# A change to a kernel

A Trainium2 kernel in raw Bass. Each change is traced through the code before it is run; then its result is given, and at the end why.

## The inputs

From the reference program:

~~~python
D_MODEL = 1024
BATCH = 1
SEQ = 256
DEPTH = 2
DEC_BATCH = 8
DEC_SEQ = 1
PAST_LEN = 1024
PAGE_SIZE = 128
HEAD_DIM = 128
ROPE_THETA = 500000.0
EPS = 1e-6
QBLK = 128
NEG = -1e30
N_EVEN = (DEPTH + 1) // 2
N_ODD = DEPTH // 2
A_HEADS = 4
A_QK_DIM = HEAD_DIM // 2
A_WIDTH = A_HEADS * HEAD_DIM
B_HEADS = 4
B_WIDTH = B_HEADS * HEAD_DIM
IDX_HEADS = 4
IDX_DIM = 64
IDX_TOPK = 256
C_HEADS = 4
C_WIDTH = C_HEADS * HEAD_DIM
CMP_BLK = 32
CMP_STRIDE = 16
CMP_HIDDEN = 256
SEL_BLK = 64
N_SEL = 16
C_WINDOW = 512
FORCE_BONUS = 1e4
D_PAIRS = ((128, 1), (512, 4), (2048, 16))
D_HEADS = 4
D_WIDTH = D_HEADS * HEAD_DIM
EVEN_SPLITS = (A_WIDTH, A_WIDTH, A_WIDTH, A_WIDTH, B_WIDTH, HEAD_DIM, HEAD_DIM, B_WIDTH, IDX_HEADS * IDX_DIM, IDX_DIM, IDX_HEADS)
E_EVEN = sum(EVEN_SPLITS)
ODD_SPLITS = (C_WIDTH, HEAD_DIM, HEAD_DIM, HEAD_DIM, HEAD_DIM, HEAD_DIM, HEAD_DIM, 3 * C_HEADS, C_WIDTH) + (D_WIDTH,) * (3 * len(D_PAIRS)) + (D_WIDTH,)
E_ODD = sum(ODD_SPLITS)
~~~

The reference program's inputs, by name, type and shape:

~~~text
x_prompt: float32 [1, 256, 1024]
x_sample: float32 [8, 1, 1024]
cache_a_k: float32 [1, 80, 128, 4, 2, 64]
cache_a_v: float32 [1, 80, 128, 4, 128]
cache_b_k: float32 [1, 80, 128, 128]
cache_b_v: float32 [1, 80, 128, 128]
cache_b_idx: float32 [1, 80, 128, 64]
cache_c_cmp_k: float32 [1, 80, 128, 128]
cache_c_cmp_v: float32 [1, 80, 128, 128]
cache_c_sel_k: float32 [1, 80, 128, 128]
cache_c_sel_v: float32 [1, 80, 128, 128]
state_c_win_k: float32 [1, 8, 512, 128]
state_c_win_v: float32 [1, 8, 512, 128]
state_d_k0: float32 [1, 8, 128, 4, 128]
state_d_v0: float32 [1, 8, 128, 4, 128]
state_d_k1: float32 [1, 8, 512, 4, 128]
state_d_v1: float32 [1, 8, 512, 4, 128]
state_d_k2: float32 [1, 8, 1024, 4, 128]
state_d_v2: float32 [1, 8, 1024, 4, 128]
page_table: int32 [8, 8]
pre_norm: float32 [2, 1024]
post_norm: float32 [2, 1024]
w_in_even: float32 [1, 1024, 3652]
w_out_even: float32 [1, 1024, 1024]
diff_lambda: float32 [1, 4, 64]
w_in_odd: float32 [1, 1024, 6924]
w_out_odd: float32 [1, 1024, 1024]
cmp_pos: float32 [1, 2, 32, 128]
cmp_w1: float32 [1, 2, 32, 128, 256]
cmp_w2: float32 [1, 2, 256, 128]
~~~

## The kernel

This version passes the check below. Parts that the changes do not touch are left out, as marked.

~~~python
import math
from contextlib import ExitStack
import numpy as np
import concourse.bass as bass
from concourse import mybir
F32 = mybir.dt.float32
I32 = mybir.dt.int32
ALU = mybir.AluOpType
ACT = mybir.ActivationFunctionType
AX = mybir.AxisListType
D = 1024
KT = D // 128
HD = 128
H = 4
NB = 8
# ... lines 16 to 33 left out
CB, CS, CH = 32, 16, 256
NC_S, NC_P = 63, 15
NSEL = 17
WIN = 512
TOPK_P, TOPK_S = 64, 256
# ... lines 39 to 97 left out
        self.full, self.free, self.view, self.banks = full, free, view, banks
        self.made = self.read = 0
    def claim(self, k=1):
        at = self.made % self.banks
        self.made += k
        self.filling = self.view[:, at * 512:(at + k) * 512]
        return max(0, self.made - self.banks)
    def arrive(self, k=1):
        at = self.read % self.banks
        self.read += k
        self.reading = self.view[:, at * 512:(at + k) * 512]
        return self.read
def ap(view, *dims, at=0):
    return bass.AP(view.tensor, view.offset + at, [list(view.ap[0])] + [list(d) for d in dims])
def build(nc, ins, outs):
    ctx = ExitStack()
    with ctx:
# ... lines 115 to 117 left out
        def sem(name):
            if name not in sems:
                sems[name] = ctx.enter_context(nc.semaphore(name))
            return sems[name]
# ... lines 122 to 125 left out
        ring = sb("ring", [128, SLOTS * SLOT])
        Z = sb("Z", [128, 3 * E_ODD])
# ... lines 128 to 142 left out
        PT = sb("PT", [128, 768])
        BM = sb("BM", [128, 384])
# ... lines 145 to 148 left out
        posT = sb("posT", [128, 64])
        W2 = sb("W2", [128, 2, 2, HD])
        bias1 = sb("bias1", [128, 2, 2])
# ... lines 152 to 163 left out
        T = Ring(sem("T_full"), sem("T_free"), psum[:, 0:1024], 2)
        S = Ring(sem("S_full"), sem("S_free"), psum[:, 1024:2048], 2)
        P = Ring(sem("P_full"), sem("P_free"), psum[:, 2048:3072], 2)
        O = Ring(sem("O_full"), sem("O_free"), psum[:, 3072:4096], 2)
        items, place, released = [], {}, {}
        def item(name, queue, parts):
            place[name] = (len(items) % SLOTS, None)
            items.append((name, queue, parts))
# ... lines 172 to 178 left out
        def weights(kind, l, w, cs):
            for c, n in cs:
                src = w[0].rearrange("(k p) n -> p k n", p=128)[:, :, c:c + n]
                item(f"{kind}{l}_{c}", "sp", [("w", src, n)])
        def gathered(name, cache, cols, per_slot):
# ... lines 184 to 193 stand in the diff
        for i, c in enumerate(chunks(0)):
# ... lines 195 to 206 stand in the diff
        weights("wout", 0, w_out[0], [(0, 512), (512, 512)])
# ... lines 208 to 215 stand in the diff
            item(n + "_0", "sp", [("full", ins[w][0].rearrange("b (p r) d -> p b (r d)", r=4))])
        for kv in "kv":
            for g, (_, d) in enumerate(PAIRS):
                src = ins[f"state_d_{kv}{g}"][0].rearrange("b (n j) h e -> n j b (h e)", j=d)[:, 0]
                item(f"d{kv}_{g}", "sp", [("rows", src, DN[g])])
        weights("wout", 1, w_out[1], [(0, 512), (512, 512)])
        order = {n: i for i, (n, _, _) in enumerate(items)}
        arrival, arrived = {}, {}
        for i, (n, queue, parts) in enumerate(items):
            s = f"slot_{'loaded' if queue == 'sp' else 'gathered'}{i % SLOTS}"
            arrived[s] = arrived.get(s, 0) + 16 * len(parts)
            arrival[n] = (sem(s), arrived[s])
        def slot_of(name):
            s = order[name] % SLOTS
            return ring[:, s * SLOT:(s + 1) * SLOT]
        level, seen, marks, latest = {}, {}, {}, [None, 0]
        def count(s, by=1):
            level[s.name] = level.get(s.name, 0) + by
            latest[:] = [s, level[s.name]]
            return level[s.name]
        def due(who, name, k=1):
            seen[who, name] = seen.get((who, name), 0) + k
            return seen[who, name]
        def mark(name, s, value):
            marks[name] = (s, value)
        def release(name, s, value):
            released[name] = (s, value)
# ... lines 243 to 245 left out
        rowsT = Z[:, R0:R0 + 8208]
        Y = [Z[:, R0 + t * D:R0 + (t + 1) * D] for t in range(3)]
        kc_rows = Z[:, R0 + 8208:R0 + 8208 + 1024]
        hid = xT[:, :, :].rearrange("p k c -> p (k c)")[:, 0:1024]
        hid2 = xT[:, :, :].rearrange("p k c -> p (k c)")[:, 1024:2048]
        kept_keys = SM[:, :, :].rearrange("p a c -> p (a c)")[0:8, 512:1536]
        preps, units = {0: [], 1: []}, {0: [], 1: []}
# ... lines 253 to 325 left out
        def stream(eng, i, name, parts):
# ... lines 327 to 329 left out
            for part in parts:
                if part[0] == "w":
                    _, src, n = part
                    eng.dma_start(ap(slot[:, 0:1], [n, KT], [1, n]), src).then_inc(arrived, 16)
                elif part[0] == "full":
                    _, src = part
                    a, b = src.shape[1:]
                    eng.dma_start(ap(slot[:, 0:1], [b, a], [1, b]), src).then_inc(arrived, 16)
                elif part[0] == "rows":
                    _, src, n = part
# ... lines 340 to 383 left out
        for name, n in [(f"d_{kv}{g}", 512) for g in range(3) for kv in "kv"] + [("c_win_k", 128), ("c_win_v", 128)]:
            src, dst = ins["state_" + name], outs["s_" + name]
            old, new = src.shape[2], dst.shape[2]
            kept = new - 1
            for b in range(NB):
                m = kept * n // 16
                MOVES.append((bass.AP(dst.tensor, dst.offset + b * new * n, [[m, 16], [1, m]]),
                              bass.AP(src.tensor, src.offset + (b * old + old - kept) * n, [[m, 16], [1, m]])))
        block = ctx.enter_context(nc.Block())
        @block.tensor
        def _(pe):
            mm = nc.tensor.matmul
# ... lines 396 to 434 stand in the diff
                for _ in range(n):
                    if next(steps, "end") == "end":
                        break
            def second(kv, hid, step, nb, n):
# ... lines 439 to 464 left out
            def decode_rows(w, n):
                pe.wait_ge(P.free, P.claim())
                out = P.filling
                for k in range(KT):
                    g = 32 * (k % 4)
                    last = mm(out[g:g + 32, 0:n], xTs[:, k, :], w[:, k * n:(k + 1) * n], start=k < 4, stop=k >= 4)
                last.then_inc(P.full, 1)
            def decode_sum(n):
                pe.wait_ge(sem("partials"), due("pe", "partials"))
# ... lines 474 to 480 stand in the diff
                    w = slot_of(f"win{l}_{c}")
# ... lines 482 to 487 stand in the diff
                    between(i)
                decode_sum(cs[-1][1])
            def project_out(l, tile_done):
                ws = []
                for c in (0, 512):
                    pe.wait_ge(*arrival[f"wout{l}_{c}"])
# ... lines 494 to 524 left out
            def output(u, n):
# ... lines 526 to 535 left out
                pe.wait_ge(T.free, T.made)
# ... lines 537 to 545 left out
            def attention(l, us, n0, between):
                for i in range(len(us) + 1):
                    for p in preps[l]:
                        if p["at"] == FIRST_UNIT[n0] + i and i < len(us):
                            do_prep(l, p)
# ... lines 551 to 557 stand in the diff
                for j in (0, 1):
# ... lines 559 to 570 left out
                pe.wait_ge(T.free, T.made)
# ... lines 572 to 581 left out
            def dec_query(z, q, w, k, wk):
# ... lines 583 to 589 left out
                pe.wait_ge(T.free, T.made)
            def dec_own_key(w):
# ... lines 592 to 598 stand in the diff
                    pe.wait_ge(sem("dec_mask"), due("pe", "dec_mask"))
                    for half in range(2):
                        mm(out[0:32, half * 512:(half + 1) * 512], C("e32", 8),
                           SR[0:8, half * 512:(half + 1) * 512], start=True, stop=False)
                jobs = [(b, half) for b in range(NB) for half in range(tiles // 4)]
                filled = [None] * len(jobs)
                for i in range(len(jobs) + 1):
                    if i < len(jobs):
                        b, half = jobs[i]
                        pe.wait_ge(*arrival[f"{name}_{b // per_slot}"])
                        slot = slot_of(f"{name}_{b // per_slot}")
                        pe.wait_ge(T.free, T.claim())
                        tp = T.filling
                        for j in range(4):
                            c = (b % per_slot) * tiles * w + (half * 4 + j) * w
                            last = tr(tp[0:w, j * 128:(j + 1) * 128], slot[:, c:c + w])
                        last.then_inc(T.full, 1)
                        filled[i] = T.made
# ... lines 617 to 622 stand in the diff
                                  KTs[0:w, (i - 1) % 2, :], start=b == 0 and not masked, stop=b == NB - 1)
                        if i < len(jobs):
                            last.then_inc(sem("keys_used"), 1)
                last.then_inc(S.full, 2)
            def dec_probs_T(rows, tiles):
# ... lines 628 to 644 left out
            def dec_values(name, per_slot, tiles, z, v):
# ... lines 646 to 655 left out
                mm(out[0:32, 0:HD], PNT[0:8, 0, 0:32], z[0:8, v:v + HD], start=False, stop=True).then_inc(O.full, 1)
# ... lines 657 to 659 left out
            def dec_shared(z, name, per_slot, tiles, q, k, v, masked, new_query, vper):
                if new_query:
                    dec_query(z, q, HD, k, HD)
                else:
# ... lines 664 to 666 left out
                    pe.wait_ge(T.free, T.made)
                dec_own_key(HD)
                dec_scores(name + "k", per_slot, tiles, HD, masked)
# ... lines 670 to 677 stand in the diff
                        b, rq = i // 2, i % 2
                        pe.wait_ge(T.free, T.claim())
                        tp = T.filling
                        for j in range(4):
                            c = b * 1024 + (rq * 4 + j) * 128
                            last = tr(tp[:, j * 128:(j + 1) * 128], slot[:, c:c + 128])
                        last.then_inc(T.full, 1)
                    release(f"rows{kv}_{half}", T.full, T.made)
                pe.wait_ge(T.free, T.made)
            def broadcast_query(zs, q, b):
                pe.wait_ge(O.free, O.claim())
                out = O.filling
                mm(out[:, :], ap(C("one8", 8)[:, b:b + 1], [0, 128]), zs[0:8, q:q + 512],
                   start=True, stop=True).then_inc(O.full, 1)
# ... lines 692 to 698 left out
            for l in (0, 1):
                z, zs = zt[l], zt[l][2]
                if l == 0:
                    def between(i):
                        if i == 2:
                            pe.wait_ge(sem("own_a"), due("pe", "own_a"))
                            pe.wait_ge(O.free, O.claim())
# ... lines 706 to 714 stand in the diff
                    pe.wait_ge(O.free, O.claim())
# ... lines 716 to 725 stand in the diff
                    for half in range(2):
                        last = mm(out[0:8, half * 512:(half + 1) * 512], small[0:32, 16:24],
# ... lines 728 to 730 left out
                    out = O.filling
# ... lines 732 to 746 stand in the diff
                        tp = T.filling
                        for j in range(4):
# ... lines 749 to 763 stand in the diff
                    pe.wait_ge(sem("pd_pairs"), due("pe", "pd_pairs"))
                    pe.wait_ge(O.free, O.claim())
                    out = O.filling
                    for b in range(NB):
                        pe.wait_ge(*arrival[f"av_{b}"])
# ... lines 769 to 773 left out
                        release(f"av_{b}", sem("av_used"), b + 1)
# ... lines 775 to 780 left out
                    mm(out[0:32, 0:1], C("e32", 8), small[0:8, 50:51], start=True, stop=True).then_inc(O.full, 1)
                    dec_shared(zs, "b", 4, 8, EVEN["qb"], EVEN["kb"], EVEN["vb"], True, True, 4)
                else:
                    def between(i):
                        if i != CMP_AT:
                            return
                        pe.wait_ge(P.free, P.made - 2)
                        pe.wait_ge(T.free, T.claim())
                        tp = T.filling
                        for j in range(4):
                            c = ODD["kcr"] if j < 2 else ODD["vcr"]
                            last = tr(tp[:, j * 128:(j + 1) * 128], z[j % 2][:, c:c + 128])
                        last.then_inc(T.full, 1)
                        pe.wait_ge(T.free, T.made)
                        for kv in range(2):
                            folded(kv, "w1p", lambda r: ap(QK[:, 5, kv * 256 + r:kv * 256 + r + 1], [CS, NC_P]), NC_P)
                            release(f"w1p{kv}_0", P.full, P.made)
                            release(f"w1p{kv}_1", P.full, P.made)
                            second(kv, BM[:, 0:80], 16, 1, NC_P)
                        pe.wait_ge(sem("kcp_roped"), due("pe", "kcp_roped"))
                        pe.wait_ge(T.free, T.claim())
                        tp = T.filling
# ... lines 803 to 809 stand in the diff
                    for b in range(NB):
                        last = mm(out[0:32, 0:NC_S], QD[:, b, :], kcT[:, b, 0:NC_S], start=b == 0, stop=b == NB - 1)
# ... lines 812 to 846 left out
                    for g in range(3):
# ... lines 848 to 855 left out
                        if g < 2:
                            last.then_inc(sem("dv_used"), 1)
                            release(f"dv_{g}", sem("dv_used"), g + 1)
# ... lines 859 to 864 left out
                pe.wait_ge(T.free, T.made)
# ... lines 866 to 869 left out
                if l == 0:
                    to_xT(1, "xn", lambda t, k: PD[:, k * 128:(k + 1) * 128], 2)
                    pe.wait_ge(T.free, T.made)
        @block.scalar
# ... lines 874 to 891 stand in the diff
                copy(PT[:, 0:n], pp[:, 0:n]).then_inc(P.free, 1)
                eng.wait_ge(P.free, count(P.free))
# ... lines 894 to 911 stand in the diff
                    .then_inc(sem("squares"), 1)
# ... lines 913 to 916 left out
            def to_xT(t):
                n = TOK[t][1]
                for half in range(2):
# ... lines 920 to 925 left out
                    copy(dst, ap(tp[:, 0:1], [128, 4], [1, n])).then_inc(T.free, 1)
                    eng.wait_ge(T.free, count(T.free))
            def rows_out(dst, n):
                eng.wait_ge(P.full, P.arrive())
                pp = P.reading
# ... lines 931 to 943 left out
            def project(l, between):
                cs = chunks(l)
                z = zt[l]
                for i in range(len(cs) + 1):
                    if i < len(cs):
                        c, n = cs[i]
                        rows_out(z[0][:, c:c + n], n)
                    if i:
                        cp, np_ = cs[i - 1]
                        rows_out(z[2][0:8, cp:cp + np_], np_)
                        mark(("z", l, i - 1), *latest)
                    if i < len(cs):
                        rows_out(z[1][:, c:c + n], n)
                        partials(n)
                    if i:
                        for name in GATES[l].get(i - 1, ()):
                            gate(l, name)
                    if i < len(cs):
                        between(i)
# ... lines 963 to 980 left out
            def exps(u, n):
                eng.wait_ge(*marks[("s", n)])
                nk = u["nk"]
                for m in range(u["maps"]):
                    x = SM[:, n % 2, m * nk:(m + 1) * nk]
                    signal, by = (sem("exp_a" if u["kind"] == "a" else "probs"), 1) if m == u["maps"] - 1 else (sem("act_chain"), 1)
                    act(x, x, ACT.Exp, scale=-1.0, bias=stat[:, (n % 2) * 4 + m:(n % 2) * 4 + m + 1],
                        accum_out=stat[:, 64 + (n % 4) * 4 + m:65 + (n % 4) * 4 + m]).then_inc(signal, by)
                    eng.wait_ge(signal, count(signal, by))
            def probs_T(u, n):
                blocks = u["pmaps"] * u["kt"]
                for i0 in range(0, blocks, 4):
# ... lines 993 to 995 left out
                    if i0 == 0 and n:
# ... lines 997 to 1008 stand in the diff
            def dec_query(w, with_key, dense=True):
                eng.wait_ge(T.full, T.arrive())
                tp = T.reading
                copy(ap(QD[0:w, 0, 0:1], [36, NB], [1, H]), ap(tp[0:w, 0:1], [1, NB], [8, H]))\
                    .then_inc(sem("act_chain"), 1)
                eng.wait_ge(sem("act_chain"), count(sem("act_chain")))
                signal, by = (sem("act_chain"), 1) if with_key else (T.free, 1)
                copy(ap(QF[0:w, 0:1], [4, NB], [1, H]), ap(tp[0:w, 0:1], [1, NB], [8, H])).then_inc(signal, by)
                eng.wait_ge(signal, count(signal, by))
                if with_key:
                    copy(KN[0:w, :], tp[0:w, 32:40]).then_inc(T.free, 1)
                    eng.wait_ge(T.free, count(T.free))
            def dec_scores(tiles, w):
                n = NB * tiles // 4
                base = seen.get(("act", "keys_used"), 0)
                for i in range(n):
                    eng.wait_ge(T.full, T.arrive())
                    tp = T.reading
                    if i >= 2:
                        eng.wait_ge(sem("keys_used"), base + i - 1)
                    copy(KTs[0:w, i % 2, :], tp[0:w, :]).then_inc(T.free, 1)
                    eng.wait_ge(T.free, count(T.free))
                seen["act", "keys_used"] = base + n - 1
# ... lines 1032 to 1043 left out
            def dec_new(rows, n, s):
                eng.wait_ge(T.full, T.arrive())
                tp = T.reading
                copy(PNT[:, 0:n, 0:rows], ap(tp[0:8, 0:1], [rows, n], [1, rows])).then_inc(T.free, 1)
# ... lines 1048 to 1050 left out
            def dec_shared(tiles, n, new_query):
                if new_query:
                    dec_query(HD, True)
                else:
                    eng.wait_ge(T.full, T.arrive())
                    tp = T.reading
                    copy(KN[:, :], tp[:, 0:8]).then_inc(T.free, 1)
                    eng.wait_ge(T.free, count(T.free))
                dec_scores(tiles, HD)
# ... lines 1060 to 1067 stand in the diff
                        copy(ap(rowsT[:, b * 1024 + rq * 4:b * 1024 + rq * 4 + 1], [1, 4], [8, 128]),
                             ap(tp[:, 0:1], [128, 4], [1, 128])).then_inc(T.free, 1)
                        eng.wait_ge(T.free, count(T.free))
# ... lines 1071 to 1074 left out
            copy(posT[:, :], tp[:, 0:64]).then_inc(T.free, 1)
# ... lines 1076 to 1082 left out
            cache_rows(0)
            for l in (0, 1):
                z, zs = zt[l], zt[l][2]
                if l == 1:
                    eng.wait_ge(sem("out0"), 16 * len(OUTS0))
# ... lines 1088 to 1096 stand in the diff
                        w = 512 if j < 2 else 256
                        if j == 0:
# ... lines 1099 to 1109 stand in the diff
                        copy(kcT[:, half * 4:half * 4 + 4, 0:NC_S],
                             ap(tp[:, 0:1], [128, 4], [1, NC_S])).then_inc(T.free, 1)
# ... lines 1112 to 1118 stand in the diff
                    tp = T.reading
                    copy(SA[:, :], tp[:, :]).then_inc(T.free, 1)
# ... lines 1121 to 1123 left out
                else:
                    def between(i):
                        if i != CMP_AT:
                            return
                        eng.wait_ge(T.full, T.arrive())
                        tp = T.reading
                        copy(QK[:, 5, :], tp[:, :]).then_inc(T.free, 1)
# ... lines 1131 to 1137 stand in the diff
                                act(x, x, ACT.Tanh, scale=GELU_C).then_inc(signal, by)
                                eng.wait_ge(signal, count(signal, by))
                        eng.wait_ge(T.full, T.arrive())
                        tp = T.reading
                        copy(kcTp[:, 0:NC_P], tp[:, 0:NC_P]).then_inc(T.free, 1)
                        eng.wait_ge(T.free, count(T.free))
# ... lines 1144 to 1150 left out
                    copy(ap(PD[0:NC_S, 0:1], [36, NB], [1, H]), ap(tp[0:NC_S, 0:1], [4, NB], [1, H]))\
                        .then_inc(sem("act_chain"), 1)
                    eng.wait_ge(sem("act_chain"), count(sem("act_chain")))
# ... lines 1154 to 1165 left out
                    for g in range(3):
                        n = DN[g]
                        signal, by = (T.free, 1) if g == 2 else (sem("act_chain"), 1)
# ... lines 1169 to 1176 left out
                            .then_inc(sem("act_chain"), 1)
                        eng.wait_ge(sem("act_chain"), count(sem("act_chain")))
# ... lines 1179 to 1196 left out
        def _(eng):
# ... lines 1198 to 1217 left out
                eng.wait_ge(sem("hid"), due("dve", "hid"))
# ... lines 1219 to 1225 left out
                eng.sem_inc(sem("gelu_in"), 1)
                count(sem("gelu_in"))
# ... lines 1228 to 1281 left out
            def score_a(b):
                eng.wait_ge(*arrival[f"ak_{b}"])
                slot = slot_of(f"ak_{b}")
                eng.wait_ge(O.full, O.arrive())
                o = O.reading
                kv3 = ap(slot[:, 0:1], [512, ROWS], [1, 512])
                tt(kv3, kv3, ap(o[:, 0:1], [0, ROWS], [1, 512]), mul).then_inc(O.free, 1)
                eng.wait_ge(O.free, count(O.free))
                V.tensor_reduce(ap(SA[:, b * 8:b * 8 + 1], [64, ROWS], [1, 8]),
                                ap(slot[:, 0:1], [512, ROWS], [64, 8], [1, 64]), AX.X, add)\
                    .then_inc(sem("dve_chain"), 1)
                eng.wait_ge(sem("dve_chain"), count(sem("dve_chain")))
                release(f"ak_{b}", *latest)
            def soft(u, n):
# ... lines 1296 to 1300 left out
                step = 512 if u["kind"] == "a" else nk
                for m in range(u["maps"]):
                    signal, by = (S.free, u["banks"]) if m == u["maps"] - 1 else (sem("dve_chain"), 1)
# ... lines 1304 to 1359 left out
            def attention(l, us, n0, between=lambda: None):
                for i in range(len(us) + 2):
                    if i < len(us):
                        soft(us[i], n0 + i)
                        between()
                    if 1 <= i <= len(us) and us[i - 1]["kind"] == "a":
                        combine(us[i - 1], n0 + i - 1)
                    if i >= 2:
                        finish(us[i - 2], n0 + i - 2, l)
# ... lines 1369 to 1375 left out
            def fill(steps, n=1000):
                for _ in range(n):
                    if next(steps, "end") == "end":
                        break
# ... lines 1380 to 1407 left out
            def head_rows(kind, wide):
                eng.wait_ge(O.full, O.arrive())
                o = O.reading
                src = ap(o[0:32, 0:1], [128 if wide else 0, H], [1, 128])
# ... lines 1412 to 1488 left out
            for l in (0, 1):
                z, zs = zt[l], zt[l][2]
                n_chunks = len(chunks(l))
                for i in range(n_chunks):
# ... lines 1493 to 1497 left out
                    if l == 0 and i == 1:
                        tt(RT[0:8, 0:256], zs[0:8, 0:256], zs[0:8, 512:768], mul).then_inc(sem("dve_chain"), 1)
# ... lines 1500 to 1503 left out
                        tt(RT[0:8, 0:256], zs[0:8, 256:512], zs[0:8, 768:1024], mul).then_inc(sem("dve_chain"), 1)
# ... lines 1505 to 1510 left out
                        V.tensor_tensor_reduce(out=small[0:64, 0:8], in0=o[0:64, 0:8], in1=C("hm64", 64), scale=1.0,
# ... lines 1512 to 1519 stand in the diff
                        for kv in range(2):
# ... lines 1521 to 1523 left out
                            if kv == 0:
                                V.tensor_copy(BM[0:NC_P, 128:256], s[0:NC_P, 0:128]).then_inc(S.free, 2)
                                eng.wait_ge(S.free, count(S.free, 2))
                                rope(BM[0:NC_P, 128:129], 1, HD, 16, C("ropecp", NC_P))
                            else:
                                V.tensor_copy(VCp[0:NC_P, :], s[0:NC_P, 0:128]).then_inc(S.free, 2)
# ... lines 1530 to 1535 left out
                if l == 0:
# ... lines 1537 to 1541 left out
                        .then_inc(O.free, 1)
# ... lines 1543 to 1548 stand in the diff
                       0.0, None, ALU.max).then_inc(S.free, 2)
# ... lines 1550 to 1557 stand in the diff
                    s = S.reading
# ... lines 1559 to 1565 left out
                    filler = topk(work, TOPK_S, small[0:8, 52:60])
                    attention(0, units[0][0:8], 0, lambda: fill(filler, 2))
                    for t in (0, 1):
                        nk = 128 * (t + 1)
                        acc = SM[:, t, 0:nk]
                        for j in (0, 1):
                            eng.wait_ge(S.full, S.arrive())
                            s = S.reading
                            for i in (0, 1):
                                w = z[t][:, EVEN["wi"] + 2 * j + i:EVEN["wi"] + 2 * j + i + 1]
                                dst = acc if j + i == 0 else SM[:, t, 256:256 + nk]
                                signal, by = (S.free, 1) if i else (sem("dve_chain"), 1)
# ... lines 1578 to 1848 left out
def kernel(**inputs):
# ... lines 1850 to 1852 left out
    arrays, ins, outs = {}, {}, {}
# ... lines 1854 to 1856 left out
        ins[name] = nc.dram_tensor(f"in_{name}", a.shape, mybir.dt.from_np(a.dtype), kind="ExternalInput").ap()
    shapes = out_shapes()
    for name, shape in shapes:
        outs[name] = nc.dram_tensor(f"out_{name}", shape, F32, kind="ExternalOutput").ap()
# ... lines 1861 to 1863 left out
~~~

## The check

Each version is built for the chip and then run in the instruction-level simulator with its race detector on. The run must end, and the outputs must be finite and agree with the reference within bounds. A version can fail by a data race, a semaphore race, a deadlock, NaN or inf, wrong values, a read of memory that it has not written, or a refusal by the build. The simulator fills memory that was never written with NaN and refuses most reads of bytes that still belong to an earlier tile.

## Change 1, to the kernel above

~~~diff
--- before.py
+++ after.py
@@ -184,10 +184,9 @@
             for s in range(0, NB, per_slot):
                 item(f"{name}_{s // per_slot}", "pool",
                      [("gather", cache, b, (b - s) * ROWS * cols, ROWS * cols) for b in range(s, s + per_slot)])
-        def w1(tag, kv):
-            for half in range(2):
-                src = ins["cmp_w1"][0, kv, half * 16:half * 16 + 16].rearrange("r d h -> d r h")
-                item(f"{tag}{kv}_{half}", "sp", [("full", src)])
+        def w1(tag, kv, half):
+            src = ins["cmp_w1"][0, kv, half * 16:half * 16 + 16].rearrange("r d h -> d r h")
+            item(f"{tag}{kv}_{half}", "sp", [("full", src)])
         gathered("rows0", ins["cache_c_cmp_k"], HD, 4)
         def gathered_one(name, cache, b):
             item(f"{name}_{b}", "pool", [("gather", cache, b, 0, ROWS * 512)])
@@ -195,12 +194,14 @@
             weights("win", 0, w_in[0], [c])
             if i >= 2:
                 gathered_one("ak", ins["cache_a_k"], i - 2)
+        gathered_one("ak", ins["cache_a_k"], 6)
+        w1("w1s", 0, 0)
         gathered("idx", ins["cache_b_idx"], 64, 8)
-        gathered_one("ak", ins["cache_a_k"], 6)
         gathered_one("ak", ins["cache_a_k"], 7)
-        w1("w1s", 0)
+        w1("w1s", 0, 1)
         gathered("rows1", ins["cache_c_cmp_v"], HD, 4)
-        w1("w1s", 1)
+        w1("w1s", 1, 0)
+        w1("w1s", 1, 1)
         gathered("av", ins["cache_a_v"], 512, 1)
         gathered("bk", ins["cache_b_k"], HD, 4)
         gathered("bv", ins["cache_b_v"], HD, 4)
@@ -208,8 +209,9 @@
         for i, c in enumerate(chunks(1)):
             weights("win", 1, w_in[1], [c])
             if i == CMP_AT:
-                w1("w1p", 0)
-                w1("w1p", 1)
+                for kv in range(2):
+                    for half in range(2):
+                        w1("w1p", kv, half)
         gathered("ck", ins["cache_c_sel_k"], HD, 4)
         gathered("cv", ins["cache_c_sel_v"], HD, 4)
         for n, w in (("wk", "state_c_win_k"), ("wv", "state_c_win_v")):
@@ -396,39 +398,40 @@
             def tr(out, in_):
                 n = in_.shape[0]
                 return nc.tensor.transpose(out, in_, C("ident", n)[:, 0:n])
-            def folded(kv, tag, lhs, m):
-                pe.wait_ge(*arrival[f"{tag}{kv}_0"])
-                a = slot_of(f"{tag}{kv}_0")
-                pe.wait_ge(*arrival[f"{tag}{kv}_1"])
-                b = slot_of(f"{tag}{kv}_1")
-                pe.wait_ge(P.free, P.claim())
-                out = P.filling
-                for r in range(CB):
+            def folded(kv, tag, lhs, m, rs=range(CB)):
+                pe.wait_ge(T.free, T.claim())
+                out = T.filling
+                for r in rs:
+                    if r % 16 == 0:
+                        pe.wait_ge(*arrival[f"{tag}{kv}_{r // 16}"])
+                        w = slot_of(f"{tag}{kv}_{r // 16}")
                     g = 32 * (r % 4)
-                    last = mm(out[g:g + m, 0:CH], lhs(r), (a if r < 16 else b)[:, (r % 16) * CH:(r % 16 + 1) * CH],
-                              start=r < 4, stop=r >= CB - 4)
-                last.then_inc(P.full, 1)
+                    last = mm(out[g:g + m, 0:CH], lhs(r), w[:, (r % 16) * CH:(r % 16 + 1) * CH],
+                              start=r < rs[0] + 4, stop=r > rs[-1] - 4)
+                last.then_inc(T.full, 1)
                 pe.wait_ge(sem("hid_partials"), due("pe", "hid_partials"))
-                pe.wait_ge(P.free, P.claim())
-                out = P.filling
+                pe.wait_ge(T.free, T.claim())
+                out = T.filling
                 for h in range(2):
                     last = mm(out[:, h * 16:h * 16 + m], PT[:, 512 + h * 128:512 + (h + 1) * 128], C("fold")[:, 0:m],
                               start=True, stop=True)
-                last.then_inc(P.full, 1)
+                last.then_inc(T.full, 1)
             def compress(kv):
-                pe.wait_ge(*arrival[f"w1s{kv}_0"])
-                a = slot_of(f"w1s{kv}_0")
-                pe.wait_ge(*arrival[f"w1s{kv}_1"])
-                b = slot_of(f"w1s{kv}_1")
-                for h in range(2):
-                    pe.wait_ge(P.free, P.claim())
-                    hp = P.filling
-                    for r in range(CB):
-                        w = (a if r < 16 else b)[:, (r % 16) * CH + h * 128:(r % 16) * CH + h * 128 + 128]
-                        last = mm(hp[:, 0:512], w, ap(rowsT[:, r:r + 1], [CS, 512]), start=r == 0, stop=r == CB - 1)
-                        if r == CB - 1:
-                            last.then_inc(P.full, 1)
-                            release(f"w1s{kv}_0", P.full, P.made)
+                pe.wait_ge(P.free, P.claim(2))
+                out = P.filling
+                for r in range(CB):
+                    if r % 16 == 0:
+                        pe.wait_ge(*arrival[f"w1s{kv}_{r // 16}"])
+                        w = slot_of(f"w1s{kv}_{r // 16}")
+                    for h in range(2):
+                        last = mm(out[:, h * 512:(h + 1) * 512],
+                                  w[:, (r % 16) * CH + h * 128:(r % 16) * CH + h * 128 + 128],
+                                  ap(rowsT[:, r:r + 1], [CS, 512]), start=r == 0, stop=r == CB - 1)
+                        if r == 15 and h == 1:
+                            last.then_inc(sem("w1_used"), 1)
+                            release(f"w1s{kv}_0", sem("w1_used"), kv + 1)
+                        if r == CB - 1 and h == 1:
+                            last.then_inc(P.full, 2)
                             release(f"w1s{kv}_1", P.full, P.made)
                         yield
             def fill(steps, n=1000):
@@ -474,7 +477,7 @@
                 pe.wait_ge(P.free, P.claim())
                 out = P.filling
                 mm(out[0:8, 0:n], C("fold")[:, 0:8], PT[:, 0:n], start=True, stop=True).then_inc(P.full, 1)
-            def project(l, between):
+            def project(l, between, halfway=lambda i: None):
                 cs = chunks(l)
                 for i, (c, n) in enumerate(cs):
                     pe.wait_ge(*arrival[f"win{l}_{c}"])
@@ -482,6 +485,7 @@
                     prompt_rows(0, w, n)
                     if i:
                         decode_sum(cs[i - 1][1])
+                        halfway(i)
                     prompt_rows(1, w, n)
                     decode_rows(w, n)
                     release(f"win{l}_{c}", P.full, P.made)
@@ -551,7 +555,7 @@
                     if i < len(us):
                         scores(us[i], n0 + i)
                     if i:
-                        between()
+                        between(i)
                         output(us[i - 1], n0 + i - 1)
             def index_prompt():
                 z = zt[0]
@@ -592,7 +596,7 @@
                 pe.wait_ge(O.free, O.claim())
                 out = O.filling
                 mm(out[0:32, 0:8], QF[0:w, :], KN[0:w, :], start=True, stop=True).then_inc(O.full, 1)
-            def dec_scores(name, per_slot, tiles, w, masked):
+            def dec_scores(name, per_slot, tiles, w, masked, between=lambda: None):
                 pe.wait_ge(S.free, S.claim(2))
                 out = S.filling
                 if masked:
@@ -617,6 +621,7 @@
                         if b % per_slot == per_slot - 1 and half == tiles // 4 - 1:
                             release(f"{name}_{b // per_slot}", T.full, T.made)
                     if i:
+                        between()
                         b, half = jobs[i - 1]
                         pe.wait_ge(T.free, filled[i - 1])
                         last = mm(out[0:32, half * 512:(half + 1) * 512], QD[0:w, b, :],
@@ -670,8 +675,8 @@
                 dec_probs_T(32, [(r * 128, 128) for r in range(tiles)])
                 dec_new_T(32, 1)
                 dec_values(name + "v", vper, tiles, z, v)
-            def cache_rows(kv):
-                for half in range(2):
+            def cache_rows(kv, halves=(0, 1)):
+                for half in halves:
                     pe.wait_ge(*arrival[f"rows{kv}_{half}"])
                     slot = slot_of(f"rows{kv}_{half}")
                     for i in range(8):
@@ -706,9 +711,11 @@
                             out = O.filling
                             mm(out[0:64, 0:8], C("e64", 8), small[0:8, 32:40], start=True, stop=True)\
                                 .then_inc(O.full, 1)
-                        if i >= 2:
+                            broadcast_query(zs, 0, 0)
+                    def halfway(i):
+                        if i >= 3:
                             broadcast_query(zs, 0, i - 2)
-                    project(0, between)
+                    project(0, between, halfway)
                     pe.wait_ge(sem("roped"), due("pe", "roped"))
                     dec_query(zs, EVEN["qi"], 64, EVEN["ki"], 64)
                     dec_own_key(64)
@@ -716,10 +723,11 @@
                     out = O.filling
                     mm(out[0:32, 0:4], C("e32", 8), zs[0:8, EVEN["wi"]:EVEN["wi"] + 4],
                        start=True, stop=True).then_inc(O.full, 1)
-                    dec_scores("idx", 8, 8, 64, False)
                     broadcast_query(zs, 0, 6)
                     broadcast_query(zs, 0, 7)
-                    folded(0, "w1s", lambda r: posT[:, r:r + 1], 1)
+                    folded(0, "w1s", lambda r: posT[:, r:r + 1], 1, range(0, 16))
+                    filler = compress(0)
+                    dec_scores("idx", 8, 8, 64, False, lambda: fill(filler, 2))
                     pe.wait_ge(sem("relu_rows"), due("pe", "relu_rows"))
                     pe.wait_ge(S.free, S.claim(2))
                     out = S.filling
@@ -732,15 +740,23 @@
                     mm(out[0:8, 0:1], small[0:32, 16:24], SR[0:32, 1024:1025], start=True, stop=True)\
                         .then_inc(O.full, 1)
                     mark("index_rows", O.full, O.made)
-                    filler = compress(0)
-                    attention(0, units[0][0:8], 0, lambda: fill(filler, 5))
+                    folded(0, "w1s", lambda r: posT[:, r:r + 1], 1, range(16, 32))
+                    filler2 = compress(1)
+                    def compress_between(i):
+                        if i <= 4:
+                            fill(filler, 8)
+                        elif i <= 6:
+                            cache_rows(1, (i - 5,))
+                        elif i == 7:
+                            folded(1, "w1s", lambda r: posT[:, CB + r:CB + r + 1], 1, range(0, 16))
+                            fill(filler2, 8)
+                        else:
+                            fill(filler2, 8)
+                    attention(0, units[0][0:8], 0, compress_between)
                     index_prompt()
-                    fill(filler)
-                    cache_rows(1)
-                    folded(1, "w1s", lambda r: posT[:, CB + r:CB + r + 1], 1)
+                    fill(filler2, 16)
+                    folded(1, "w1s", lambda r: posT[:, CB + r:CB + r + 1], 1, range(16, 32))
                     second(0, hid, 512, NB, NC_S)
-                    filler = compress(1)
-                    fill(filler, 4)
                     pe.wait_ge(sem("kc_roped"), due("pe", "kc_roped"))
                     for half in range(2):
                         pe.wait_ge(T.free, T.claim())
@@ -749,15 +765,16 @@
                             b = half * 4 + j
                             last = tr(tp[:, j * 128:j * 128 + NC_S], kc_rows[0:NC_S, b * HD:(b + 1) * HD])
                         last.then_inc(T.full, 1)
+                    fill(filler2, 8)
                     pe.wait_ge(sem("topk_prompt"), due("pe", "topk_prompt"))
-                    attention(0, units[0][8:12], 8, lambda: fill(filler, 6))
+                    attention(0, units[0][8:12], 8, lambda i: fill(filler2, 6))
                     pe.wait_ge(sem("scores_a"), due("pe", "scores_a"))
                     pe.wait_ge(S.free, S.claim(2))
                     out = S.filling
                     for r in range(ROWS):
                         last = tr(out[0:64, r * 128:(r + 1) * 128], SA[:, r * 64:(r + 1) * 64])
                     last.then_inc(S.full, 2)
-                    fill(filler)
+                    fill(filler2)
                     dec_probs_T(64, [(r * 128, 128) for r in range(ROWS)])
                     dec_new_T(64, 1)
                     second(1, hid, 512, NB, NC_S)
@@ -803,7 +820,7 @@
                         tr(tp[:, 0:NC_P], BM[0:NC_P, 128:256]).then_inc(T.full, 1)
                     project(1, between)
                     pe.wait_ge(sem("roped"), due("pe", "roped"))
-                    attention(1, units[1], 12, lambda: None)
+                    attention(1, units[1], 12, lambda i: None)
                     dec_query(zs, ODD["qc"], HD, None, 0)
                     pe.wait_ge(S.free, S.claim(2))
                     out = S.filling
@@ -874,18 +891,13 @@
         def _(eng):
             act = nc.scalar.activation
             copy = nc.scalar.copy
-            def hidden(kv, n, out, one_bank):
+            def hidden(kv, hp, step, n, out, free, banks):
                 for h in range(2):
-                    if h == 0 or not one_bank:
-                        eng.wait_ge(P.full, P.arrive())
-                        hp = P.reading
-                    src = hp[:, h * 16:h * 16 + n] if one_bank else hp[:, 0:n]
-                    signal, by = (sem("act_chain"), 1) if one_bank and h == 0 else (P.free, 1)
-                    act(out[h], src, ACT.Identity, bias=bias1[:, kv, h:h + 1]).then_inc(signal, by)
+                    signal, by = (free, banks) if h else (sem("act_chain"), 1)
+                    act(out[h], hp[:, h * step:h * step + n], ACT.Identity, bias=bias1[:, kv, h:h + 1]).then_inc(signal, by)
                     eng.wait_ge(signal, count(signal, by))
                 eng.sem_inc(sem("hid"), 1)
                 count(sem("hid"))
-                eng.wait_ge(sem("gelu_in"), due("act", "gelu_in"))
             def partials(n):
                 eng.wait_ge(P.full, P.arrive())
                 pp = P.reading
@@ -894,18 +906,25 @@
                 eng.sem_inc(sem("partials"), 1)
                 count(sem("partials"))
             def hid_partials():
-                eng.wait_ge(P.full, P.arrive())
-                pp = P.reading
-                copy(PT[:, 512:512 + CH], pp[:, 0:CH]).then_inc(P.free, 1)
-                eng.wait_ge(P.free, count(P.free))
+                eng.wait_ge(T.full, T.arrive())
+                pp = T.reading
+                copy(PT[:, 512:512 + CH], pp[:, 0:CH]).then_inc(T.free, 1)
+                eng.wait_ge(T.free, count(T.free))
                 eng.sem_inc(sem("hid_partials"), 1)
                 count(sem("hid_partials"))
-            def position(kv):
+            def position(kv, half):
                 hid_partials()
-                eng.wait_ge(P.full, P.arrive())
-                pp = P.reading
-                copy(bias1[:, kv, :], ap(pp[:, 0:1], [16, 2])).then_inc(P.free, 1)
-                eng.wait_ge(P.free, count(P.free))
+                eng.wait_ge(T.full, T.arrive())
+                pp = T.reading
+                if half == 0:
+                    copy(bias1[:, kv, :], ap(pp[:, 0:1], [16, 2])).then_inc(T.free, 1)
+                    eng.wait_ge(T.free, count(T.free))
+                else:
+                    act(bias1[:, kv, 0:1], pp[:, 0:1], ACT.Identity, bias=bias1[:, kv, 0:1])\
+                        .then_inc(sem("act_chain"), 1)
+                    eng.wait_ge(sem("act_chain"), count(sem("act_chain")))
+                    act(bias1[:, kv, 1:2], pp[:, 16:17], ACT.Identity, bias=bias1[:, kv, 1:2]).then_inc(T.free, 1)
+                    eng.wait_ge(T.free, count(T.free))
             def norm(t, src):
                 n = TOK[t][1]
                 act(PD[0:n, 1024:2048], src[0:n], ACT.Square, accum_out=stat[0:n, 60 + t:61 + t])\
@@ -997,12 +1016,13 @@
                         eng.wait_ge(*marks[("o", n - 1)])
                     copy(PT[0:u["kw"], i0 * 128:(i0 + k) * 128], tp[0:u["kw"], 0:k * 128]).then_inc(T.free, 1)
                     eng.wait_ge(T.free, count(T.free))
-            def attention(l, us, n0):
+            def attention(l, us, n0, between=lambda i: None):
                 for i in range(len(us) + 1):
                     for p in preps[l]:
                         if p["at"] == FIRST_UNIT[n0] + i and i < len(us):
                             do_prep(l, p)
                     if i:
+                        between(i)
                         probs_T(us[i - 1], n0 + i - 1)
                     if i < len(us):
                         exps(us[i], n0 + i)
@@ -1060,8 +1080,8 @@
                 dec_exp(32, n)
                 dec_pd(tiles)
                 dec_new(32, 1, "dec_pd")
-            def cache_rows(kv):
-                for b in range(NB):
+            def cache_rows(kv, bs=range(NB)):
+                for b in bs:
                     for rq in range(2):
                         eng.wait_ge(T.full, T.arrive())
                         tp = T.reading
@@ -1088,9 +1108,20 @@
                 if l == 0:
                     project(0, lambda i: None)
                     dec_query(64, True)
+                    position(0, 0)
                     dec_scores(8, 64)
-                    position(0)
-                    attention(0, units[0][0:8], 0)
+                    position(0, 1)
+                    def compress_between(i):
+                        if i == 5:
+                            eng.wait_ge(P.full, P.arrive(2))
+                            hp = P.reading
+                            hidden(0, hp, 512, 512, [hid[:, 0:512], hid[:, 512:1024]], P.free, 2)
+                            cache_rows(1, range(0, 4))
+                        if i == 6:
+                            cache_rows(1, range(4, 8))
+                        if i == 7:
+                            position(1, 0)
+                    attention(0, units[0][0:8], 0, compress_between)
                     for j in range(3):
                         eng.wait_ge(T.full, T.arrive())
                         tp = T.reading
@@ -1099,11 +1130,10 @@
                             eng.wait_ge(*marks[("qk", 2)])
                         copy(QK[0:64, j, 0:w], tp[0:64, 0:w]).then_inc(T.free, 1)
                         eng.wait_ge(T.free, count(T.free))
-                    hidden(0, 512, [hid[:, 0:512], hid[:, 512:1024]], False)
+                    eng.wait_ge(sem("gelu_in"), due("act", "gelu_in"))
                     act(hid2, hid2, ACT.Tanh, scale=GELU_C).then_inc(sem("gelu_tanh"), 1)
                     eng.wait_ge(sem("gelu_tanh"), count(sem("gelu_tanh")))
-                    cache_rows(1)
-                    position(1)
+                    position(1, 1)
                     for half in range(2):
                         eng.wait_ge(T.full, T.arrive())
                         tp = T.reading
@@ -1112,7 +1142,10 @@
                         eng.wait_ge(T.free, count(T.free))
                     attention(0, units[0][8:12], 8)
                     dec_exp(64, 1025)
-                    hidden(1, 512, [hid[:, 0:512], hid[:, 512:1024]], False)
+                    eng.wait_ge(P.full, P.arrive(2))
+                    hp = P.reading
+                    hidden(1, hp, 512, 512, [hid[:, 0:512], hid[:, 512:1024]], P.free, 2)
+                    eng.wait_ge(sem("gelu_in"), due("act", "gelu_in"))
                     act(hid2, hid2, ACT.Tanh, scale=GELU_C).then_inc(sem("gelu_tanh"), 1)
                     eng.wait_ge(sem("gelu_tanh"), count(sem("gelu_tanh")))
                     eng.wait_ge(T.full, T.arrive())
@@ -1131,7 +1164,10 @@
                         eng.wait_ge(T.free, count(T.free))
                         for kv in range(2):
                             hid_partials()
-                            hidden(kv, NC_P, [BM[:, 0:NC_P], BM[:, 16:16 + NC_P]], True)
+                            eng.wait_ge(T.full, T.arrive())
+                            hp = T.reading
+                            hidden(kv, hp, 16, NC_P, [BM[:, 0:NC_P], BM[:, 16:16 + NC_P]], T.free, 1)
+                            eng.wait_ge(sem("gelu_in"), due("act", "gelu_in"))
                             for h in range(2):
                                 x = BM[:, 32 + 16 * h:32 + 16 * h + NC_P]
                                 signal, by = (sem("gelu_tanh"), 1) if h else (sem("act_chain"), 1)
@@ -1512,8 +1548,8 @@
                                                scalar=0.0, op0=mul, op1=add, accum_out=small[0:64, 11:12])\
                             .then_inc(O.free, 1)
                         eng.wait_ge(O.free, count(O.free))
-                    if l == 0 and i >= 2:
-                        score_a(i - 2)
+                    if l == 0 and 1 <= i <= 6:
+                        score_a(i - 1)
                     if l == 1 and i == CMP_AT - 1:
                         hx = [BM[:, 0:NC_P], BM[:, 16:16 + NC_P]]
                         x2 = [BM[:, 32:32 + NC_P], BM[:, 48:48 + NC_P]]
@@ -1543,6 +1579,8 @@
                     eng.wait_ge(O.free, count(O.free))
                     ts(small[0:32, 16:24], C("bm32", 32), small[0:32, 10:11], None, mul).then_inc(sem("dve_chain"), 1)
                     eng.wait_ge(sem("dve_chain"), count(sem("dve_chain")))
+                    score_a(6)
+                    score_a(7)
                     eng.wait_ge(S.full, S.arrive(2))
                     s = S.reading
                     ts(ap(SR[0:32, 0:1], [1, ROWS], [ROWS, 128]), ap(s[0:32, 0:1], [128, ROWS], [1, 128]),
@@ -1550,8 +1588,6 @@
                     eng.wait_ge(S.free, count(S.free, 2))
                     ts(SR[0:32, 1024:1025], small[0:32, 9:10], 0.0, None, ALU.max).then_inc(sem("relu_rows"), 1)
                     eng.wait_ge(sem("relu_rows"), count(sem("relu_rows")))
-                    score_a(6)
-                    score_a(7)
                     eng.sem_inc(sem("scores_a"), 1)
                     count(sem("scores_a"))
                     eng.wait_ge(S.full, S.arrive(2))
~~~

### Trace

1. Hunks in order.
- `w1(tag, kv, half)` makes one item per call.
- Item order becomes `ak_6`, `w1s0_0`, `idx_0`, `ak_7`, `w1s0_1`, `rows1_*`, `w1s1_0`, `w1s1_1`; ring slots shift.
- The `w1p` items keep their names and order.
- `folded` moves from ring P to ring T and takes a range `rs`. `compress` claims both P banks, loops r outside h, and adds semaphore `w1_used`.
- `project` gains `halfway`; `attention` passes `i`; `dec_scores` gains `between`; `cache_rows` gains `halves`.
- `broadcast_query` calls move; `folded(0)` and `folded(1)` are split in halves; `compress` is spread over the indexer and attention.
- ScalarE: `hidden` takes its bank; `hid_partials` and `position` read T; `position` sums two halves into `bias1`; the `gelu_in` wait moves to the callers.
- VectorE: `score_a(i - 1)` for i = 1..6; `score_a(6)`, `score_a(7)` come earlier.

2. Ring O, layer 0. The old code ran `broadcast_query` for i ≥ 2 in the loop and 6, 7 afterwards, so i runs 0..7. New TensorE order: `between(2)` gives the `e64` matmul and broadcast 0; `halfway(3..7)` gives broadcasts 1..5. VectorE's loop calls `score_a(i - 1)` for i = 1..6, which is b = 0..5, after the `tensor_tensor_reduce` of trip 1. After the loop TensorE fills own key, `wi`, 6, 7; VectorE now takes `score_a(6)`, `score_a(7)` before its `S.arrive(2)`. The fill and arrival orders agree.

3. Ring T order, layer 0. TensorE: query, `folded(0, 0..15)` (2 banks), 16 `dec_scores` jobs, `folded(0, 16..31)`, attention with `cache_rows(1)` at i = 5, 6 (8 banks each) and `folded(1, 0..15)` at i = 7. ScalarE: `dec_query`, `position(0, 0)`, `dec_scores(8, 64)`, `position(0, 1)`, `cache_rows(1, range(0, 4))` at 5, `range(4, 8)` at 6 (2 arrivals per b, 8 each), `position(1, 0)` at 7, each before `probs_T`. After `index_prompt`, `folded(1, 16..31)` pairs with `position(1, 1)`. The sequence matches.

4. Generator counts. `compress` yields 32 × 2 = 64 times. In `dec_scores`, jobs = 8 × 2 = 16 and `between()` runs for i = 1..16: 32 steps, r = 0..15. Attention i = 1..4 adds 32; the 64th step emits `then_inc(P.full, 2)` before its yield. `filler2`: 8 + 8 + 16 = 32 (r = 0..15), then 8, then 4 × 6 = 24, total 64. Both finish, and ScalarE's `P.arrive(2)` meets each.

5. P bank alignment. Does `P.claim(2)` start at `at = 0`? The old code made 2 claims per `folded` and 2 per `compress`, so parity does not change through layer 0, but the count of claims in `prompt_rows` is left out. If each makes one claim, a chunk makes 4 and 8 chunks make 32, which is even. The two `h` groups sit in separate banks, so each `start=r == 0` clears only its own bank.

6. `bias1` and `rowsT`. `position(0, 0)` writes `bias1[:, 0, :]`, `position(0, 1)` adds to it, and `hidden(0)` at i = 5 follows on ScalarE behind `T.free` self-waits. `cache_rows(1)` overwrites `rowsT` only after `eng.wait_ge(P.full, P.arrive(2))`, which is the end of `compress(0)`. TensorE starts `compress(1)` after `pe.wait_ge(T.free, T.made)` at the end of `cache_rows`. Both close. Whether `hid`, which lies in `xT`, is free at i = 5 rests on lines that are left out.

7. Release of `w1s{kv}_0`. It is now `w1_used` at kv + 1, on the matmul r = 15, h = 1. `folded(0, 0..15)` reads that slot earlier on TensorE, and the Trainium skill, "TensorE: Matmul & The Clock Gate", states that matmuls start and end in program order. The same holds for kv = 1. `w1s{kv}_1` is released at `P.full` after r = 31, later than `folded(kv, 16..31)`. Closed.

8. Layer 1, `between(CMP_AT)`. These lines are unchanged:
`folded(kv, "w1p", ...)`, `release(f"w1p{kv}_0", P.full, P.made)`, `release(f"w1p{kv}_1", P.full, P.made)`.
Before the change, `folded` made two P claims, so `P.made` named its own last matmul. Now `folded` claims and increments only T. Let N be `P.made` after `decode_rows` of chunk `CMP_AT`. Old release for kv = 0: `P_full ≥ N + 2`. New: `P_full ≥ N`, reached by `last.then_inc(P.full, 1)` in `decode_rows`, before any of the 32 matmuls that read `w[:, (r % 16) * CH:...]`. For kv = 1 the value moves only if `second` claims P; its body is left out, but VectorE frees its result with `S.free, 2`, so it fills S. All four releases then carry N, the same value as `release(f"win1_{c}", ...)` for that chunk.

9. What the release guards. `stream` has its wait lines left out; `released` exists to hold back the item that reuses a slot, and `arrival` counts per slot. The item `SLOTS` places after `w1p0_0` is a later `win1` chunk or a `ck` gather, written by DMA into the same bytes of `ring`. Its gate `P_full ≥ N` says nothing of the `folded` matmuls. Nothing printed makes SP or Pool wait on `T_full` or on `hid_partials`.

10. Does queue order close it? The items near `CMP_AT` run `win1_c`, `w1p0_0`, `w1p0_1`, `w1p1_0`, `w1p1_1`, `win1_c+1`. A queue reaches the refill of `w1p0_0` after the refill of the slot before it, which is `win1_c`, released at N as well. All earlier slots are released at or below N. So at `P_full = N` the refills of `win1_c` and of all four `w1p` slots pass their gates together, while TensorE still has four transposes, `pe.wait_ge(T.free, T.made)` and 64 matmuls on those slots ahead. No later release stands in front of them. The refill also has no edge from the earlier load of the slot: TensorE waits on `arrival["w1p0_0"]` only inside `folded`, after N, so two DMAs into one slot and two increments of one `slot_loaded` semaphore may be in flight together.

11. ScalarE in layer 1. `hid_partials()` and `T.arrive()` take the two T banks of each `folded`, then `kcTp` takes the next one. The order agrees with TensorE, so no deadlock arises here. `pe.wait_ge(P.free, P.made - 2)` is unchanged.

12. Weighing. The layer 0 reorder balances in steps 2 to 7, with the slot count, `stream` and the `hid` hand-over left out, so an earlier deadlock or race there is possible but not shown. The stale release in step 8 is present on every schedule: a DMA write into a `w1p` slot is unordered with the first load and with the matmul reads. A semaphore report on the shared slot semaphore is the nearest alternative. The forecast is a data race on `ring`.

Verdict before the run: it fails with a data race (chance of passing: 10 in 100).

### Result

The version failed with a data race.

~~~text
RaceCondition: Single-core race (core 0)
WRITE(ring) without proper synchronization with prior op WRITE(ring) that updates slot_loaded2 to 144, but this WRITE only waited on slot_loaded2 >= 128. Both are SDMA packets (numbered per (queue, engine) ring, over the whole run, in the order their producers registered them): prior is packets on HWDGE queue of SP (qSPDynamicHW) engines 0,1,2,3,4,5,6,7,8,9,10,11,12,13,14,15 (#52 on engine 0); current is packets on HWDGE queue of SP (qSPDynamicHW) engines 0,1,2,3,4,5,6,7,8,9,10,11,12,13,14,15 (#55 on engine 0): same ring (engine 0), but no packet from #52 up to (not including) #55 carries DMB  [cut]
Prior Instruction I-6371 :  SP DMACopy wait:S[P_full]>=55 out=[dt.float32@ring_set+8192:[[12288, 128], [256, 16], [1, 256]]] in=[dt.float32@in_cmp_w1_set:[[256, 128], [32768, 16], [1, 256]]] queue=qSPDynamicHW mode=Copy oob_is_err=True cce_op=AluOpType.bypass single_packet=False ant_dge_precooked=True  update:S[slot_loaded2]+=16
Current Instruction I-6377 :  SP DMACopy wait:S[P_full]>=63 out=[dt.float32@ring_set+8192:[[12288, 128], [256, 16], [1, 256]]] in=[dt.float32@in_cmp_w1_set+1572864:[[256, 128], [32768, 16], [1, 256]]] queue=qSPDynamicHW mode=Copy oob_is_err=True cce_op=AluOpType.bypass single_packet=False ant_dge_precooked=True  update:S[slot_loaded2]+=16
~~~

## Trying a fix

Step 8 found this. In the message, cut at its end, `I-6371` loads `w1p0_0`; `I-6377` refills slot 2 with `w1p1_1` at the stale `P_full` >= 63, leaving `slot_loaded2` = 144 unawaited. All four `w1p` releases need `folded`'s new count, `T.full` at `T.made`.

~~~diff
--- before.py
+++ after.py
@@ -812,6 +812,6 @@
                         for kv in range(2):
                             folded(kv, "w1p", lambda r: ap(QK[:, 5, kv * 256 + r:kv * 256 + r + 1], [CS, NC_P]), NC_P)
-                            release(f"w1p{kv}_0", P.full, P.made)
-                            release(f"w1p{kv}_1", P.full, P.made)
+                            release(f"w1p{kv}_0", T.full, T.made)
+                            release(f"w1p{kv}_1", T.full, T.made)
                             second(kv, BM[:, 0:80], 16, 1, NC_P)
                         pe.wait_ge(sem("kcp_roped"), due("pe", "kcp_roped"))
~~~

`T.made` names the second matmul group of `folded`, issued after its arrival waits and its 32 weight matmuls, so a refill follows both the first load and every read. The slot waits of the loads that `folded(0)` needs name only earlier `win1` releases, so no cycle appears through them. TensorE raises `T_full` in order, as the `rows` releases already use. The remaining risk is a later fault hidden by this one, in left-out lines; passing is the likelier outcome. Chance of passing: 86 in 100.

The patched version passed the check.

The run confirms that no race is reported once all four `w1p` releases count on T. The patch cures the fault and keeps the whole reorder of the change. The refills also wait for the fold matmuls of `folded`, as they did before the change. That all four releases need the new count is too strong: where SP takes its items in order, the refills of `w1p0_1` and `w1p1_1` come behind those of `w1p0_0` and `w1p1_0`, whose patched waits already cover both halves of the same `folded`. The wait lines of `stream` are left out, and the releases were not tested singly, and the patched version was not run on a chip. That `folded(0)`'s loads depend on `win1` releases rests partly on left-out lines.

## Why change 1 failed

The rule comes from the code: a refill must be ordered after the slot's arrival wait and its last read. A release does this when it names an increment that proves the slot's load and its last read complete, or when the queue has already waited for such an increment. Before the change `folded` made both its claims on P, so `P.made` met the rule.

A chip would be harmed. The Trainium skill, "DMA: Bandwidth & Descriptors", states that a shared queue does not order two DMAs' writes. The refill could also replace the kv = 0 weights before or while TensorE reads them (not run).

The trace in hindsight. Step 8 decided it; step 10 named the reported kind of pair, load against refill.

Step 9 is false where it names the refill of `w1p0_0`: "a later `win1` chunk or a `ck` gather". A `ring` row of 12288 and loads of 16 × 256 = 4096 give three slots, so the refill is `w1p1_1`. Its "Nothing printed makes SP or Pool wait on `T_full`" is false as worded: `release(f"rows{kv}_{half}", T.full, T.made)` and the releases in `dec_scores` do so for other items. No such wait for the count of these `folded` calls stands in front of the reported refill, so the conclusion holds. Step 10's "all four `w1p` slots" is false: the four items occupy three slots.

Steps 5, 6, 8 (`second`) and 9 rested on left-out lines. The patched version keeps the layer 0 reorder and passes, which settles bank alignment and the `hid` hand-over for the simulator. No second fault showed.

To carry over. When a helper moves from one PSUM ring to another, check every caller's `release` that reads the old ring's counter after the call. The value must still name an increment that proves the slot's load and its last read complete, unless an earlier wait in the refill's queue already does.
